# A change to a kernel

A Trainium2 kernel in Tile. Each change is traced through the code before it is run; then its result is given, and at the end why.

## The inputs

From the reference program:

~~~python
D_MODEL = 1024
BATCH = 1
SEQ = 256
DEPTH = 2
GRID_W = 64
HEAD_DIM = 64
BLOCK = 128
A_HEADS = 8
A_KV = 2
B_HEADS = 8
B_KV = 2
WINDOW = 128
C_HEADS = 16
NA_ROWS = 8
NA_COLS = 16
MEM_LEN = 256
M_HEADS = 4
M_HEAD_DIM = 128
MEM_W = M_HEADS * M_HEAD_DIM
REL_BUCKETS = 32
REL_MAX_DIST = 128
ROPE_THETA = 10000.0
EPS = 1e-6
MIX_EVEN = A_HEADS * HEAD_DIM + B_HEADS * HEAD_DIM + MEM_W
MIX_ODD = C_HEADS * HEAD_DIM + MEM_W
SPLIT_EVEN = [A_HEADS * HEAD_DIM, A_KV * HEAD_DIM, A_KV * HEAD_DIM,
              B_HEADS * HEAD_DIM, B_KV * HEAD_DIM, B_KV * HEAD_DIM,
              MEM_W, MIX_EVEN]
SPLIT_ODD = [C_HEADS * HEAD_DIM, C_HEADS * HEAD_DIM, C_HEADS * HEAD_DIM,
             MEM_W, MIX_ODD]
IN_EVEN = sum(SPLIT_EVEN)
IN_ODD = sum(SPLIT_ODD)
N_EVEN = (DEPTH + 1) // 2
N_ODD = DEPTH // 2
DEPTH_2 = 1
ATT_WIDTH = D_MODEL // 2
N_ATT_HEADS = ATT_WIDTH // HEAD_DIM
CONV_WIDTH = D_MODEL - ATT_WIDTH
CONV_K = 3
N_MEM_HEADS = 4
D_FF = 4 * D_MODEL
def setup_inputs(seed=0):
    out = dict(first_inputs(seed))
    for name, value in second_inputs(seed + 1).items():
        if name != "x":
            out[name + "_2"] = value
    return out
def setup_inputs(seed=0):
    import zlib
    import numpy as np
    out = dict(_drawn_inputs(seed))
    spreads = {}
    factors = {'norm_gain': 3.595,
     'mem_norm_gain': 8.0,
     'q_norm_a': 8.0,
     'k_norm_a': 8.0,
     'sink_b': 8.0,
     'g_mix_2': 3.605,
     'g_attn_out_2': 8.0,
     'g_conv_out_2': 8.0,
     'g_xattn_2': 8.0,
     'g_mem_2': 8.0,
     'g_mlp_2': 5.023,
     'g_final_2': 2.737}
    for name, (base, spread) in spreads.items():
        noise = np.random.default_rng([zlib.crc32(name.encode()), seed]).standard_normal(out[name].shape)
        drawn = base * np.exp(spread * noise) if base else spread * noise
        out[name] = __import__('jax').numpy.asarray(drawn.astype(out[name].dtype))
    for name, factor in factors.items():
        out[name] = (out[name] * factor).astype(out[name].dtype)
    return out
~~~

## The kernel

This version passes the check below. Parts that the changes do not touch are left out, as marked.

~~~python
import math
from collections import deque
from contextlib import ExitStack
import numpy as np
import concourse.bass as bass
import concourse.tile as tile
from concourse import mybir
F32 = mybir.dt.float32
F32R = mybir.dt.float32r
AF = mybir.ActivationFunctionType
ALU = mybir.AluOpType
AX = mybir.AxisListType
P = 128
S = 256
D = 1024
KT = D // P
EPS = 1e-6
NEG = -1e30
GAIN_ROWS = {"norm0": 0, "norm1": 8, "memn": 16, "mix": 24, "attn": 32, "conv": 36,
             "xattn": 40, "mem2": 48, "mlp": 56, "convw": 64}
N_GAIN_ROWS = 76
C_ID, C_COS, C_SIN, C_DIL, C_COL, C_END = 0, 128, 256, 384, 640, 704
class Kernel:
    def __init__(self, ctx, tc, a, out):
        self.tc, self.nc, self.a, self.out = tc, tc.nc, a, out
        pool = lambda name, bufs, **k: ctx.enter_context(tc.tile_pool(name=name, bufs=bufs, **k))
        self.base = pool("base", 1)
        self.wp = pool("wp", 4)
        self.wk = pool("wk", 2)
        self.bp = pool("bp", SLOTS)
        self.ps = pool("ps", 2, space=bass.MemoryType.PSUM)
        self.dr = pool("dr", 1, space=bass.MemoryType.DRAM)
        self.n = 0
        self.bg = deque()
        self.credit = 0.0
        self.rate = 0.0
    def name(self, s):
        self.n += 1
        return f"{s}_{self.n}"
    def psum(self, tag, shape=None):
        bufs = {"mm": 4, "sc": 2, "at": 2}[tag]
        return self.ps.tile(shape or [P, 2, S], F32, tag=tag, name=self.name(tag), bufs=bufs)
    def slot(self, shape, name, dtype=F32R):
        return self.bp.tile(shape, dtype, tag="b4", name=self.name(name), bufs=SLOTS)
    def work(self, tag, shape, bufs, dtype=F32):
        return self.wk.tile(shape, dtype, tag=tag, name=self.name(tag), bufs=bufs)
    def later(self, tag, step):
        self.bg.append((tag, step))
    def pace(self):
        self.credit = min(self.credit + self.rate, 2.0)
        while self.credit >= 1.0 and self.bg:
            self.credit -= 1.0
            self.step()
    def flush(self, tag):
        while any(t == tag for t, _ in self.bg):
            self.step()
    def step(self):
        f = self.bg.popleft()[1]
        if f:
            f()
    def consts(self):
        nc, a = self.nc, self.a
        self.x = self.base.tile([P, 2, D], F32, name="x")
        self.c = self.base.tile([P, C_END], F32, name="cst")
        for c in range(2):
            cs = slice(c * 512, (c + 1) * 512)
            nc.sync.dma_start(self.x[:, :, cs], a["x"][0, :, cs].rearrange("(t p) d -> p t d", p=P))
        rows = self.work("p", [N_GAIN_ROWS, P], PB)
        nc.scalar.dma_start(self.c[:, :P], a["const"][:, :P])
        nc.scalar.dma_start(rows, a["gains"])
        nc.scalar.dma_start(self.c[:, P:], a["const"][:, P:])
        self.mhalf = self.base.tile([P, 8], F32, name="mhalf")
        nc.gpsimd.memset(self.mhalf, -0.5)
        self.ones = self.base.tile([P, 1], F32, name="ones")
        nc.gpsimd.memset(self.ones, 1.0)
        self.ident = self.c[:, C_ID:C_ID + P]
        gp = self.psum("at")
        nc.tensor.transpose(gp[:, 0, :N_GAIN_ROWS], rows, self.ident[:N_GAIN_ROWS, :N_GAIN_ROWS])
        self.g = self.base.tile([P, N_GAIN_ROWS], F32, name="gT")
        nc.vector.tensor_copy(self.g, gp[:, 0, :N_GAIN_ROWS])
    def gcol(self, key, k):
        r = GAIN_ROWS[key] + k
        return self.g[:, r:r + 1]
    def rope_tables(self):
        nc, a = self.nc, self.a
        gq = self.base.tile([P, 2, 64], F32, name="gq")
        for i, key in enumerate(("q_norm_a", "k_norm_a")):
            nc.scalar.dma_start(gq[:, i, :], a[key].to_broadcast([P, 64]))
        cos = self.c[:, C_COS:C_COS + 128].rearrange("p (t f) -> p t f", t=2)
        sin = self.c[:, C_SIN:C_SIN + 128].rearrange("p (t f) -> p t f", t=2)
        tab = self.base.tile([P, 2, 2, 2, 64], F32, name="ropetab")
        for i in range(2):
            for t in range(2):
                nc.gpsimd.tensor_tensor(tab[:, i, 0, t, :], cos[:, t, :], gq[:, i, :], ALU.mult)
                gv = gq[:, i, :].rearrange("p (h b c) -> p h b c", h=2, b=2)
                sv = sin[:, t, :].rearrange("p (h b c) -> p h b c", h=2, b=2)
# ... lines 97 to 100 left out
    def window_bias(self):
        nc, a = self.nc, self.a
        self.sink = self.base.tile([P, 2, 8], F32, name="sink")
        nc.scalar.dma_start(self.sink[:, 0, :], a["sink_b"].to_broadcast([P, 8]))
        nc.gpsimd.tensor_scalar(self.sink[:, 1, :], self.sink[:, 0, :], -1.0, None, ALU.mult)
        rb = self.base.tile([33, 8], F32, name="rb")
# ... lines 107 to 112 left out
        nc.tensor.matmul(uf[:8, :], rb, oh, start=True, stop=True)
        us = self.work("tanh", [8, 512], 2)
        nc.scalar.activation(us, uf[:8, :], AF.Copy, scale=-1.0)
        self.wb = self.dr.tile([8, 512], F32, name="wb")
        nc.scalar.dma_start(self.wb, us)
    def load(self, w, r0, nk, c0, n):
        raw = self.wp.tile([P, nk, n], F32, tag="raw", name=self.name("raw"), bufs=3)
        self.nc.sync.dma_start(raw, w[r0:r0 + nk * P, c0:c0 + n].rearrange("(k p) c -> p k c", p=P))
        return raw
    def split(self, src):
        shape = list(src.shape)
        h = self.wp.tile(shape, F32R, tag="wh", name=self.name("wh"), bufs=4)
        l = self.wp.tile(shape, F32R, tag="wl", name=self.name("wl"), bufs=4)
        with self.tc.high_priority(offset=BOOST):
            self.nc.scalar.activation(h, src, AF.Copy)
            self.nc.vector.tensor_tensor(l, src, h.bitcast(F32), ALU.subtract)
        return h, l
    def mm3(self, out, sh, sl, mh, ml, start, stop):
        nc = self.nc
        nc.tensor.matmul(out, sh, mh, start=start, stop=False)
        nc.tensor.matmul(out, sh, ml, start=False, stop=False)
        nc.tensor.matmul(out, sl, mh, start=False, stop=stop)
    def proj_t(self, w, c0, hT, n=256, tag="mm"):
        raw = self.load(w, 0, KT, c0, n)
        po = self.psum(tag)
        for f in range(n // P):
            wh, wl = self.split(raw[:, :, f * P:(f + 1) * P])
            for k in range(KT):
                self.mm3(po[:, f, :], wh[:, k, :], wl[:, k, :], hT(0, k), hT(1, k), k == 0, k == KT - 1)
                if k % 4 == 3:
                    self.pace()
        return po[:, :n // P, :]
    def proj_n(self, pieces, nk, n, hT, banks=None, start=True, stop=True):
        nc = self.nc
        po = banks or [self.psum("mm", [P, 512]) for _ in range(2)]
        for k0, view in pieces:
            wh, wl = self.split(view)
            for t in range(2):
                ts = slice(t * P, (t + 1) * P)
                for j in range(view.shape[1]):
                    k = k0 + j
                    o = po[t][:, :n]
                    xh, xl = hT(0, k)[:, ts], hT(1, k)[:, ts]
                    nc.tensor.matmul(o, xh, wh[:, j, :], start=start and k == 0, stop=False)
                    nc.tensor.matmul(o, xh, wl[:, j, :], start=False, stop=False)
                    nc.tensor.matmul(o, xl, wh[:, j, :], start=False, stop=stop and k == nk - 1)
                self.pace()
        return po
    def wide(self, w, r0, nk, c0, n=512):
        per = 1024 // n
        for k0 in range(0, nk, 4):
            raw = self.load(w, r0 + k0 * P, 4, c0, n)
            for j in range(0, 4, per):
                yield k0 + j, raw[:, j:j + per, :]
    def square_sums(self, src, c, ms):
        for t in range(2):
            junk = self.work("p", [P, 512], PB)
            v = src[:, t, c * 512:(c + 1) * 512]
            if t:
                self.nc.vector.tensor_tensor_reduce(out=junk, in0=v, in1=v, scale=1.0 / D, scalar=0.0, op0=ALU.mult,
                                                    op1=ALU.add, accum_out=ms[:, c, t:t + 1])
            else:
                self.nc.scalar.activation(junk, v, AF.Square, scale=1.0 / 32.0, accum_out=ms[:, c, t:t + 1])
    def rstd(self, ms):
        nc = self.nc
        r = self.work("rstd", [P, 2], 4)
        nc.vector.scalar_tensor_tensor(r, ms[:, 0, :], EPS, ms[:, 1, :], ALU.add, ALU.add)
        nc.gpsimd.tensor_tensor(r, r, self.mhalf[:, :2], ALU.pow)
        return r
    def norm_t(self, src, key, ms=None, scaled=True):
        nc = self.nc
        if scaled:
            if ms is None:
                ms = self.work("ms", [P, 2, 2], 4)
                for c in range(2):
                    self.square_sums(src, c, ms)
            r = self.rstd(ms)
        tiles = [[None, None], [None, None]]
        for c in range(2):
            xn = src[:, :, c * 512:(c + 1) * 512]
            if scaled:
                xn = self.slot([P, 2, 512], "xn", F32)
                for t in range(2):
                    nc.vector.tensor_scalar(xn[:, t, :], src[:, t, c * 512:(c + 1) * 512], r[:, t:t + 1], None,
                                            ALU.mult)
            for l in range(2):
                tiles[l][c] = self.slot([P, 4, S], "hT")
            for k2 in range(2):
                pt = self.psum("at" if k2 else "sc")
                for j in range(2):
                    k = 2 * k2 + j
                    for t in range(2):
                        nc.tensor.transpose(pt[:, j, t * P:(t + 1) * P], xn[:, t, k * P:(k + 1) * P], self.ident)
                for j in range(2):
                    k = 2 * k2 + j
                    g = self.gcol(key, 4 * c + k)
                    h, l = tiles[0][c][:, k, :], tiles[1][c][:, k, :]
                    nc.scalar.activation(h, pt[:, j, :], AF.Copy, scale=g)
                    nc.vector.scalar_tensor_tensor(l, pt[:, j, :], g, h.bitcast(F32), ALU.mult, ALU.subtract)
        return lambda l, k: tiles[l][k // 4][:, k % 4, :]
    def norm_nat(self, gain, ms, after=None):
        nc = self.nc
        gb = self.slot([P, D], "gb", F32)
        nc.gpsimd.dma_start(gb, gain.rearrange("(o d) -> o d", o=1).to_broadcast([P, D]))
        r = self.rstd(ms)
        for c in range(2):
            cs = slice(c * 512, (c + 1) * 512)
            for t in range(2):
                nc.vector.scalar_tensor_tensor(self.x[:, t, cs], self.x[:, t, cs], r[:, t:t + 1], gb[:, cs],
                                               ALU.mult, ALU.mult)
            if after:
                after(c)
    def mem_norm(self, tag, src, key):
        nc = self.nc
        halves = [self.slot([P, 2, 512], "memraw", F32) for _ in range(2)]
        ms = self.work("ms", [P, 2, 2], 4)
        for c in range(2):
            nc.scalar.dma_start(halves[c], src[0, :, c * 512:(c + 1) * 512].rearrange("(t p) c -> p t c", p=P))
        def squares(c):
            for t in range(2):
                junk = self.work("p", [P, 512], PB)
                nc.scalar.activation(junk, halves[c][:, t, :], AF.Square, scale=1.0 / 32.0,
                                     accum_out=ms[:, c, t:t + 1])
        def scale():
            r = self.rstd(ms)
            for c in range(2):
                for t in range(2):
                    nc.vector.tensor_scalar(halves[c][:, t, :], halves[c][:, t, :], r[:, t:t + 1], None, ALU.mult)
        for step in (lambda: squares(0), lambda: squares(1), scale, None, None):
            self.later(tag, step)
        return self.turns(tag, halves, key)
    def norm_later(self, tag, key, ms, idle):
        nc = self.nc
        halves = [None, None]
        def scale():
            r = self.rstd(ms)
            for c in range(2):
                halves[c] = self.slot([P, 2, 512], "xn", F32)
                for t in range(2):
                    nc.vector.tensor_scalar(halves[c][:, t, :], self.x[:, t, c * 512:(c + 1) * 512], r[:, t:t + 1],
                                            None, ALU.mult)
        for step in [scale] + [None] * idle:
            self.later(tag, step)
        return self.turns(tag, halves, key)
    def turns(self, tag, halves, key):
        nc = self.nc
        tiles = [[None, None], [None, None]]
        def turn(c, k2):
            if k2 == 0:
                for l in range(2):
                    tiles[l][c] = self.slot([P, 4, S], "mT")
            pt = self.psum("at")
            for j in range(2):
                k = 2 * k2 + j
                for t in range(2):
                    nc.tensor.transpose(pt[:, j, t * P:(t + 1) * P], halves[c][:, t, k * P:(k + 1) * P], self.ident)
            for j in range(2):
                k = 2 * k2 + j
                g = self.gcol(key, 4 * c + k)
                h, l = tiles[0][c][:, k, :], tiles[1][c][:, k, :]
                nc.scalar.activation(h, pt[:, j, :], AF.Copy, scale=g)
                nc.vector.scalar_tensor_tensor(l, pt[:, j, :], g, h.bitcast(F32), ALU.mult, ALU.subtract)
        for c in range(2):
            for k2 in range(2):
                self.later(tag, lambda c=c, k2=k2: turn(c, k2))
        return lambda l, k: tiles[l][k // 4][:, k % 4, :]
    def hilo(self, h, l, po, scale=1.0):
        nc = self.nc
        nc.scalar.activation(h, po, AF.Copy, scale=scale)
        if scale == 1.0:
            nc.vector.tensor_tensor(l, po, h.bitcast(F32), ALU.subtract)
        else:
            nc.vector.scalar_tensor_tensor(l, po, scale, h.bitcast(F32), ALU.mult, ALU.subtract)
    def q_stack(self, po, scale):
        nc = self.nc
        q = self.slot([P, 4, S], "qs")
        qv = q.rearrange("p (r e) s -> p r e s", e=2)
        lo, up = slice(0, 64), slice(64, 128)
        for e, own, other in ((0, lo, up), (1, up, lo)):
            nc.scalar.activation(qv[own, :, e, :], po[own], AF.Copy, scale=scale)
            nc.vector.scalar_tensor_tensor(qv[other, :, e, :], po[own], scale, qv[own, :, e, :].bitcast(F32),
                                           ALU.mult, ALU.subtract)
        return q
    def k_stack(self, po, pairs=2):
        nc = self.nc
        if pairs == 2:
            ks = [self.slot([P, 4, S], "ks") for _ in range(2)]
        else:
            k = self.slot([P, 2, 2, S], "ks")
            ks = [k[:, 0], k[:, 1]]
        kv = [t.rearrange("p (r e) s -> p r e s", e=2) for t in ks]
        lo, up = slice(0, 64), slice(64, 128)
        for e, own, other in ((0, lo, up), (1, up, lo)):
            nc.scalar.activation(kv[0][own, :, e, :], po[own], AF.Copy)
            nc.vector.tensor_tensor(kv[1][own, :, e, :], po[own], kv[0][own, :, e, :].bitcast(F32), ALU.subtract)
            for l in range(2):
                nc.gpsimd.dma_start(kv[l][other, :, e, :], kv[l][own, :, e, :])
        return ks
    def v_pairs(self, po):
        nc = self.nc
        tiles = [[self.slot([P, 4, 192], "vp") for _ in range(2)] for _ in range(2)]
        for k in range(2):
            for l in range(2):
                nc.gpsimd.memset(tiles[l][k][:, :, 64:128].bitcast(F32), 0.0)
            src = po[k].rearrange("p (r e c) -> p r e c", e=2, c=64)
            h, l = (tiles[l][k].rearrange("p r (b c) -> p r b c", c=64)[:, :, 0::2, :] for l in range(2))
            nc.scalar.activation(h, src, AF.Copy)
            nc.vector.tensor_tensor(l, src, h.bitcast(F32), ALU.subtract)
        return tiles
    def scores_stacked(self, q, kh, kl, spans):
        nc = self.nc
        sc = self.psum("sc")
        for t, (k0, n) in enumerate(spans):
            o = sc[:, t, :n]
            nc.tensor.matmul(o, q[:, t * P:(t + 1) * P], kh[:, k0:k0 + n], start=True, stop=False)
            nc.tensor.matmul(o, q[:, t * P:(t + 1) * P], kl[:, k0:k0 + n], start=False, stop=True)
        return sc
    def scores_full(self, parts):
        sc = self.psum("sc")
        for t in range(2):
            ts = slice(t * P, (t + 1) * P)
            for i, (qh, ql, kh, kl) in enumerate(parts):
                self.mm3(sc[:, t, :], qh[:, ts], ql[:, ts], kh, kl, i == 0, i == len(parts) - 1)
        return sc
    def softmax(self, sc, bias=None, sink=None, causal=False):
        nc = self.nc
        n = [P, S] if causal else [S, S]
        p = self.work("p", [P, 2, S], PB)
        st = self.work("st", [P, 8], 8)
        nmax, ssum, rinv = st[:, 0:2], st[:, 2:4], st[:, 4:6]
        if bias is None:
            nc.vector.tensor_reduce(nmax, sc, AX.X, ALU.max, negate=True)
            src, sign = sc, 1.0
        else:
            for t in range(2):
                nc.vector.tensor_tensor_reduce(out=p[:, t, :n[t]], in0=sc[:, t, :n[t]], in1=bias[t], scale=1.0,
                                               scalar=-NEG, op0=ALU.add, op1=ALU.min, accum_out=nmax[:, t:t + 1])
            if sink is not None:
                nc.vector.tensor_scalar(nmax, nmax, sink[1], None, ALU.min)
            src, sign = p, -1.0
        for t in range(2):
            nc.scalar.activation(p[:, t, :n[t]], src[:, t, :n[t]], AF.Exp, bias=nmax[:, t:t + 1], scale=sign,
                                 accum_out=ssum[:, t:t + 1])
        if sink is not None:
            es = st[:, 6:8]
            nc.scalar.activation(es, nmax, AF.Exp, bias=sink[0])
            nc.vector.tensor_tensor(ssum, ssum, es, ALU.add)
        nc.vector.reciprocal(rinv, ssum)
        return p, rinv
    def weights(self, p, rinv, causal=False):
        nc = self.nc
        n = [P, S] if causal else [S, S]
        pt = self.psum("at")
        ph = self.work("ph", [P, 2, S], PH, F32R)
        pl = self.work("pl", [P, 2, S], PH, F32R)
        for t in range(2):
            nc.vector.tensor_scalar(p[:, t, :n[t]], p[:, t, :n[t]], rinv[:, t:t + 1], None, ALU.mult)
            for k in range(n[t] // P):
                nc.tensor.transpose(pt[:, k, t * P:(t + 1) * P], p[:, t, k * P:(k + 1) * P], self.ident)
        if causal:
            for k in range(2):
                self.hilo(ph[:, k, k * P:], pl[:, k, k * P:], pt[:, k, k * P:])
        else:
            self.hilo(ph, pl, pt)
        return ph, pl
    def pv_pair(self, w0, w1, v0, v1, causal=False):
        nc = self.nc
        po = self.psum("at")
        o = po[:, 0, :]
        first = True
        for e, (w, v) in enumerate(((w0, v0), (w1, v1))):
            ph, pl = w
            for k in range(2):
                q = slice(P, S) if causal and k else slice(0, S)
                last = e == 1 and k == 1
                nc.tensor.matmul(o[:, q], v(0, k), ph[:, k, q], start=first, stop=False)
# ... lines 389 to 392 left out
    def gate_tile(self, w, c0, hT):
        nc = self.nc
        g = self.slot([P, 4, S], "gate", F32)
        for i in range(2):
            po = self.proj_t(w, c0 + i * 256, hT)
            th = self.work("tanh", [P, 2, S], 2)
            nc.scalar.activation(th, po, AF.Tanh, scale=0.5)
            nc.vector.scalar_tensor_tensor(g[:, 2 * i:2 * i + 2, :], th, 1.0, po, ALU.add, ALU.mult)
        return g
    def gated(self, y, f, o, g):
        nc = self.nc
        t = self.work("y", [P, S], 2)
        nc.vector.scalar_tensor_tensor(t, o, 0.5, g[:, f, :], ALU.mult, ALU.mult)
        nc.scalar.activation(y[0][:, f, :], t, AF.Copy)
        nc.vector.tensor_tensor(y[1][:, f, :], t, y[0][:, f, :].bitcast(F32), ALU.subtract)
    def y_tiles(self):
        return [self.slot([P, 4, S], "y" + s) for s in "hl"]
    def out_proj(self, w, r0, y, scale=None, after=None):
        nc = self.nc
        for c in range(2):
            cs = slice(c * 512, (c + 1) * 512)
            po = self.proj_n(self.wide(w, r0, 4, c * 512), 4, 512, lambda l, k: y[l][:, k, :])
            for t in range(2):
                xv = self.x[:, t, cs]
                if scale is None:
                    nc.vector.tensor_tensor(xv, po[t], xv, ALU.add)
                else:
                    nc.vector.scalar_tensor_tensor(xv, po[t], scale[:, t:t + 1], xv, ALU.mult, ALU.add)
            if after:
                after(c)
    def sums(self):
        ms = self.work("ms", [P, 2, 2], 4)
        return ms, lambda c: self.square_sums(self.x, c, ms)
    def mem_k(self, w, memT):
        mk = [self.slot([P, 4, S], "mk") for s in "hl"]
        for i in range(2):
            po = self.proj_t(w, i * 256, memT)
            self.hilo(mk[0][:, 2 * i:2 * i + 2, :], mk[1][:, 2 * i:2 * i + 2, :], po)
        return mk
    def mem_v(self, w, c0, memT):
        mv = [self.slot([P, 2, 512], "mv") for s in "hl"]
        po = self.proj_n(self.wide(w, 0, KT, c0), KT, 512, memT)
        for k in range(2):
            self.hilo(mv[0][:, k, :], mv[1][:, k, :], po[k])
        return mv
    def mem_q(self, w, c0, hT):
        qm = [self.slot([P, 4, S], "qm") for s in "hl"]
        for i in range(2):
            po = self.proj_t(w, c0 + i * 256, hT)
            self.hilo(qm[0][:, 2 * i:2 * i + 2, :], qm[1][:, 2 * i:2 * i + 2, :], po, 128.0 ** -0.5)
        return qm
    def steps(self, tag, first, second, third, n, every):
        for i in range(n + LAG[0] + LAG[1]):
            if i < n:
                self.later(tag, lambda i=i: first(i))
            j = i - LAG[0]
            if 0 <= j < n:
                self.later(tag, lambda j=j: second(j))
            k = j - LAG[1]
            if 0 <= k < n and k % every == every - 1:
                self.later(tag, lambda k=k: third(k // every))
    def mem_heads(self, tag, qm, mk, mv, out):
        ps, ws = {}, {}
        def first(h):
            ps[h] = self.softmax(self.scores_full([(qm[0][:, h, :], qm[1][:, h, :], mk[0][:, h, :], mk[1][:, h, :])]))
        def second(h):
            ws[h] = self.weights(*ps.pop(h))
        def third(h):
            ph, pl = ws.pop(h)
            po = self.psum("at")
            hs = slice(h * P, (h + 1) * P)
            for k in range(2):
                self.mm3(po[:, 0, :], mv[0][:, k, hs], mv[1][:, k, hs], ph[:, k, :], pl[:, k, :], k == 0, k == 1)
            out(h, po[:, 0, :])
        self.steps(tag, first, second, third, 4, 1)
    def pair_heads(self, tag, n, scores, bias, sink, v, out, causal=False):
        ps, ws = {}, {}
        def first(h):
            ps[h] = self.softmax(scores(h), bias and bias(h), sink and sink(h), causal)
        def second(h):
            ws[h] = self.weights(*ps.pop(h), causal)
        def third(r):
            h = 2 * r
            out(r, self.pv_pair(ws.pop(h), ws.pop(h + 1), v(h), v(h + 1), causal))
        self.steps(tag, first, second, third, n, 2)
# ... lines 478 to 480 left out
        def rms(t):
            src = po[t][:, :n * 64]
            sq = self.work("tanh", [P, 512], 2)
            nc.scalar.activation(sq[:, :n * 64], src, AF.Square, scale=0.125)
            ms = self.work("rms", [P, 8], 2)
            nc.vector.tensor_reduce(ms[:, :n], sq[:, :n * 64].rearrange("p (h c) -> p h c", c=64), AX.X, ALU.add)
            rs[t] = self.work("rrs", [P, 8], 4)
            nc.gpsimd.tensor_scalar(rs[t][:, :n], ms[:, :n], EPS, None, ALU.add)
            nc.gpsimd.tensor_tensor(rs[t][:, :n], rs[t][:, :n], self.mhalf[:, :n], ALU.pow)
# ... lines 490 to 509 left out
    def pairs_t(self, zs, r0, n):
        pt = self.psum("at")
        for r in range(n):
            for t in range(2):
                self.nc.tensor.transpose(pt[:, r, t * P:(t + 1) * P], zs[t][:, (r0 + r) * P:(r0 + r + 1) * P],
                                         self.ident)
        return pt[:, :n, :]
    FULL = ((0, S), (0, S))
    def layer_even(self):
# ... lines 519 to 521 left out
        hT = self.norm_t(self.x, "norm0")
        def pieces():
            for k0 in range(0, KT, 2):
                raw = self.wp.tile([P, 2, 384], F32, tag="raw", name=self.name("raw"), bufs=3)
                rs = slice(k0 * P, (k0 + 2) * P)
                for d, c0, n in ((0, 512, 256), (256, 1408, 128)):
                    nc.sync.dma_start(raw[:, :, d:d + n], w_in[rs, c0:c0 + n].rearrange("(k p) c -> p k c", p=P))
                yield k0, raw
        self.tab = self.rope_tables()
        po = self.proj_n(pieces(), KT, 384, hT)
# ... lines 532 to 553 left out
        def vg(v, h):
            c = 0 if h % 2 else 64
            return lambda l, k: v[l][:, k, h // 4, c:c + P]
# ... lines 557 to 580 left out
        def wbias(h):
            w = self.wbias[h // 2][:, h % 2, 0:S]
            return [bass.AP(w.tensor, w.offset + 383 - j0, [list(w.ap[0]), [-1, S]]) for j0 in (P, 0)]
# ... lines 584 to 595 left out
        ms, after = self.sums()
        self.out_proj(w_out, 512, y["b"], after=after)
        return ms
    def heads8(self, tag, w_in, cq, ck, cv, hT, bias, out, causal=False, before=None):
# ... lines 600 to 605 left out
        def scores(h):
            i, j = divmod(h, 4)
            return self.scores_stacked(qs[i][:, j, :], ks[i][0][:, j, :], ks[i][1][:, j, :], spans)
        def vs(h):
            c = 64 if h % 2 else 0
            return lambda l, k: v[l][k][:, h // 2, c:c + P]
        if before:
            before()
        self.pair_heads(tag, 8, scores, bias, None, vs, out, causal)
    def layer_odd(self, ms):
        nc, a = self.nc, self.a
        w_in, w_out = a["w_in_odd"][0], a["w_out_odd"][0]
        self.rate = RATE[4]
        hT = self.norm_later("n", "norm1", ms, IDLE[0])
        mv = self.mem_v(a["w_mem_kv"][1], 512, self.memT)
        self.flush("n")
        self.rate = RATE[1]
        g, y = {}, {}
        out = lambda key: lambda f, o: self.gated(y[key], f, o, g[key])
        qm = self.mem_q(w_in, 3072, hT)
        g["m"] = self.gate_tile(w_in, 4608, hT)
# ... lines 627 to 630 left out
        def biases(gi):
            e = {}
            def bias(h):
                hh = 8 * gi + h
                if h % 4 == 0:
                    raw = self.slot([P, 4, 220], "rpbraw", F32)
                    for rl in range(2):
                        nc.gpsimd.dma_start(raw[rl * 64:(rl + 1) * 64],
                                            bass.AP(rpb.tensor, rpb.offset + hh * 465 + 76 + 31 * rl,
                                                    [[1, 64], [465, 4], [1, 220]]))
                    for j in range(4):
                        if j % 2 == 0:
                            e[h + j] = self.slot([P, 2, 6, 64], "rpbe", F32)
                        e[h + j] = e[h + j - j % 2]
                        w = bass.AP(raw.tensor, raw.offset + 220 * j + 218, [list(raw.ap[0]), [-31, 6], [-1, 64]])
                        nc.gpsimd.tensor_tensor(e[h + j][:, j % 2], col.unsqueeze(1).to_broadcast([P, 6, 64]), w,
                                                ALU.subtract)
                b = e[h][:, h % 2].rearrange("p j c -> p (j c)")
                return [b[:, 128:384], b[:, 0:256]]
            return bias
        self.mem2T = self.mem_norm("mem2", a["mem_2"], "mem2")
        for gi in range(2):
            key = f"c{gi}"
            y[key] = self.y_tiles()
            def gate(key=key, gi=gi):
                g[key] = self.gate_tile(w_in, 3584 + 512 * gi, hT)
            self.heads8(key, w_in, 512 * gi, 1024 + 512 * gi, 2048 + 512 * gi, hT, biases(gi), out(key), before=gate)
            if gi == 0:
                self.flush("m")
                self.out_proj(w_out, 1024, y["m"])
        self.flush("c0")
        self.out_proj(w_out, 0, y["c0"])
        self.k2 = [self.mem_k(a["w_kv_mem_2"], self.mem2T)]
        self.flush("c1")
        ms, after = self.sums()
        self.out_proj(w_out, 512, y["c1"], after=after)
        ms2, after = self.sums()
        self.later("n", lambda: self.norm_nat(a["final_norm_gain"], ms, after))
        return ms2
    def token_rms(self, sq):
        nc = self.nc
        s = self.work("y", [P, S], 2)
        nc.vector.tensor_reduce(s, sq.rearrange("p r s -> p s r"), AX.X, ALU.add)
        po = self.psum("at")
        for t in range(2):
            nc.tensor.matmul(po[:, 0, t:t + 1], s[:, t * P:(t + 1) * P], self.ones, start=True, stop=True)
        r = self.work("rstd", [P, 2], 4)
        nc.vector.tensor_scalar(r, po[:, 0, 0:2], EPS, None, ALU.add)
        nc.gpsimd.tensor_tensor(r, r, self.mhalf[:, :2], ALU.pow)
        return r
    def mixer(self, ms):
        nc, a = self.nc, self.a
        w_in, w_out = a["w_in_2"], a["w_out_2"]
        inv = 1.0 / math.sqrt(512.0)
        mem2T = self.mem2T
        self.rate = RATE[5]
        hT = self.norm_later("n", "mix", ms, IDLE[1])
        self.k2.append(self.mem_k(a["w_kv_mem_2"][:, 512:], mem2T))
        self.flush("n")
        self.rate = RATE[2]
        dil = self.c[:, C_DIL:C_DIL + 256]
        b = [dil[:, 128:256], dil]
        m, sq = {}, {}
        for key in ("attn", "conv"):
            m[key] = self.y_tiles()
            sq[key] = self.slot([P, 4, S], "sq", F32)
        def finish(key, f, o):
            gc = self.gcol(key, f)
            h, l = (t[:, f, :] for t in m[key])
            nc.scalar.activation(h, o, AF.Copy, scale=gc)
            nc.vector.scalar_tensor_tensor(l, o, gc, h.bitcast(F32), ALU.mult, ALU.subtract)
            nc.scalar.activation(sq[key][:, f, :], o, AF.Square, scale=inv)
        self.heads8("d", w_in, 0, 512, 1024, hT, lambda h: b, lambda f, o: finish("attn", f, o), True)
        for i in range(2):
            cgp = self.proj_t(w_in, 2048 + 256 * i, hT)
            cg = self.work("tanh", [P, 2, S + 2], 2)
            nc.scalar.copy(cg[:, :, :S], cgp)
            xcp = self.proj_t(w_in, 2560 + 256 * i, hT)
            u = self.work("tanh", [P, 2, S + 2], 2)
            nc.gpsimd.memset(u[:, :, 0:2], 0.0)
            nc.vector.tensor_tensor(u[:, :, 2:], xcp, cg[:, :, :S], ALU.mult)
            bgp = self.proj_t(w_in, 1536 + 256 * i, hT)
            for f in range(2):
                ff = 2 * i + f
                acc = self.work("y", [P, S], 2)
                tap = lambda j: self.gcol("convw", 4 * j + ff)
                nc.vector.tensor_scalar(acc, u[:, f, 0:S], tap(0), None, ALU.mult)
                for j in (1, 2):
                    nc.vector.scalar_tensor_tensor(acc, u[:, f, j:j + S], tap(j), acc, ALU.mult, ALU.add)
                cv = self.work("y", [P, S], 2)
                nc.vector.tensor_tensor(cv, bgp[:, f, :], acc, ALU.mult)
                finish("conv", ff, cv)
        rc = self.token_rms(sq["conv"])
        self.out_proj(w_out, 512, [t for t in m["conv"]], rc)
        self.flush("d")
        ra = self.token_rms(sq["attn"])
        ms, after = self.sums()
        self.out_proj(w_out, 0, m["attn"], ra, after)
        return ms
    def cross(self, ms):
        nc, a = self.nc, self.a
        self.rate = RATE[6]
        hT = self.norm_later("n", "xattn", ms, IDLE[2])
        self.v2 = [self.mem_v(a["w_kv_mem_2"], D, self.mem2T), None]
        self.flush("n")
        self.rate = RATE[3]
        y = [self.y_tiles(), self.y_tiles()]
        qs, ps, ws = {}, {}, {}
        def first(h):
            q, kk, f0 = qs.pop(h), self.k2[h // 2], 2 * (h % 2)
            ps[h] = self.softmax(self.scores_full([(q[:, 0, f, :], q[:, 1, f, :], kk[0][:, f0 + f, :],
                                                    kk[1][:, f0 + f, :]) for f in range(2)]))
        def second(h):
            ws[h] = self.weights(*ps.pop(h))
        def third(h):
            f0 = 2 * (h % 2)
            ph, pw = ws.pop(h)
            po = self.psum("at")
            vh, vl = self.v2[h // 2]
            for f in range(2):
                fs = slice(P * (f0 + f), P * (f0 + f + 1))
                for k in range(2):
                    self.mm3(po[:, f, :], vh[:, k, fs], vl[:, k, fs], ph[:, k, :], pw[:, k, :], k == 0, k == 1)
            yh, yl = (t[:, f0:f0 + 2, :] for t in y[h // 2])
            self.hilo(yh, yl, po)
        for h in range(4):
            if h == 2:
                self.v2[1] = self.mem_v(a["w_kv_mem_2"], D + 512, self.mem2T)
            po = self.proj_t(a["w_q_mem_2"], 256 * h, hT)
            q = self.slot([P, 2, 2, S], "q2")
            self.hilo(q[:, 0], q[:, 1], po, 1.0 / 16.0)
            qs[h] = q
            self.later(f"x{h // 2}", lambda h=h: first(h))
            self.later(f"x{h // 2}", lambda h=h: second(h))
            self.later(f"x{h // 2}", lambda h=h: third(h))
        self.flush("x0")
        self.out_proj(a["w_o_mem_2"], 0, y[0])
        self.flush("x1")
        ms, after = self.sums()
        self.out_proj(a["w_o_mem_2"], 512, y[1], after=after)
        return ms
    def mlp(self, ms):
        nc, a = self.nc, self.a
        hT = self.norm_t(self.x, "mlp", None, False)
        r = self.rstd(ms)
        r2 = self.work("rstd", [P, 2], 4)
        nc.vector.tensor_tensor(r2, r, r, ALU.mult)
        acc = [[self.psum("mm", [P, 512]) for _ in range(2)] for _ in range(2)]
        ms, after = self.sums()
        NS = 8
        gb = self.slot([P, D], "gb", F32)
        nc.gpsimd.dma_start(gb, a["g_final_2"].rearrange("(o d) -> o d", o=1).to_broadcast([P, D]))
        xg = [self.slot([P, 2, 512], "xg", F32) for _ in range(2)]
        def up(s):
            t = self.y_tiles()
            for i in range(2):
                po = self.proj_t(a["w_up_2"], 512 * s + 256 * i, hT, tag="sc" if i else "at")
                r = self.work("tanh", [P, 2, S], 2)
                nc.scalar.activation(r, po, AF.Relu)
                q = self.work("p", [P, 2, S], PB)
                nc.scalar.activation(q, r, AF.Square)
                self.hilo(t[0][:, 2 * i:2 * i + 2, :], t[1][:, 2 * i:2 * i + 2, :], q)
            return t
        def down(s, t):
            for c in range(2):
                self.proj_n(self.wide(a["w_down_2"], 512 * s, 4, 512 * c), 4, 512, lambda l, k: t[l][:, k, :],
                            banks=acc[c], start=s == 0, stop=s == NS - 1)
                if s == NS - 1:
                    for tt in range(2):
                        xv = self.x[:, tt, 512 * c:512 * c + 512]
                        nc.vector.scalar_tensor_tensor(xv, acc[c][tt], r2[:, tt:tt + 1], xv, ALU.mult, ALU.add)
                    after(c)
                    for tt in range(2):
                        cs = slice(512 * c, 512 * c + 512)
                        nc.vector.tensor_tensor(xg[c][:, tt, :], self.x[:, tt, cs], gb[:, cs], ALU.mult)
        t = up(0)
        for s in range(NS):
            t2 = up(s + 1) if s + 1 < NS else None
            down(s, t)
            t = t2
        r = self.rstd(ms)
        for c in range(2):
            for tt in range(2):
                v = xg[c][:, tt, :]
                if tt:
                    nc.scalar.activation(v, v, AF.Copy, scale=r[:, tt:tt + 1])
                else:
                    nc.vector.tensor_scalar(v, v, r[:, tt:tt + 1], None, ALU.mult)
                nc.sync.dma_start(self.out[0, tt * P:(tt + 1) * P, 512 * c:512 * c + 512], v)
    def run(self, upto=99):
        a = self.a
        self.consts()
        ms = self.layer_even()
        if upto > 1:
            ms = self.layer_odd(ms)
        if upto > 2:
            ms = self.mixer(ms)
        if upto > 3:
            ms = self.cross(ms)
        def store(c):
            cs = slice(512 * c, 512 * c + 512)
            self.nc.sync.dma_start(self.out[0, :, cs].rearrange("(t p) d -> p t d", p=P), self.x[:, :, cs])
        if upto > 4:
            self.mlp(ms)
        else:
            for c in range(2):
                store(c)
BOOST = 100
LAG = (2, 2)
SLOTS = 25
PB = 4
PH = 4
IDLE = [1, 1, 1]
RATE = [0.8, 0.8, 0.8, 0.8, 1.0, 1.0, 1.0]
# ... lines 845 to 851 left out
    cr, sr, cc, sc = (fn(x.astype(np.float64)).astype(f) for x in (ar, ac) for fn in (np.cos, np.sin))
# ... lines 853 to 860 left out
    mult = ((d >= 0) & (d <= 128)).astype(int) + ((d >= 0) & (d % 4 == 0)) + ((d >= 0) & (d % 16 == 0))
# ... lines 862 to 864 left out
    cs = np.clip(qc - 8, 0, 48)
# ... lines 866 to 879 left out
def gain_rows(given):
    names = ["norm_gain", "mem_norm_gain", "g_mix_2", "g_attn_out_2", "g_conv_out_2", "g_xattn_2", "g_mem_2", "g_mlp_2",
             "conv_w_2"]
    return np.concatenate([np.asarray(given[n]).reshape(-1, P) for n in names])
def reversed_tables(rpb):
    return np.ascontiguousarray(rpb.reshape(16, 465)[:, ::-1])
_INS = ["x", "mem", "norm_gain", "mem_norm_gain", "w_in_even", "w_out_even", "q_norm_a", "k_norm_a", "sink_b",
# ... lines 887 to 889 left out
def kernel(**inputs):
# ... lines 891 to 898 left out
    for n, v in given.items():
        arrays[f"in_{n}_dram"] = v
        args[n] = nc.dram_tensor(f"in_{n}_dram", v.shape, mybir.dt.from_np(v.dtype), kind="ExternalInput").ap()
    out = nc.dram_tensor("out_0_dram", (1, S, D), F32, kind="ExternalOutput").ap()
# ... lines 903 to 907 left out
~~~

## The check

Each version is built for the chip and then run in the instruction-level simulator with its race detector on. The run must end, and the outputs must be finite and agree with the reference within bounds. A version can fail by a data race, a semaphore race, a deadlock, NaN or inf, wrong values, a read of memory that it has not written, or a refusal by the build. The simulator fills memory that was never written with NaN and refuses most reads of bytes that still belong to an earlier tile. Tile gives a tile its slot at its first write; tiles of one tag take their slots in the order in which the code first writes them, while other ready work may be reordered; a deadlock over slots is found when the kernel is built.

## Change 1, to the kernel above

~~~diff
--- before.py
+++ after.py
@@ -38,8 +38,7 @@
         self.n += 1
         return f"{s}_{self.n}"
     def psum(self, tag, shape=None):
-        bufs = {"mm": 4, "sc": 2, "at": 2}[tag]
-        return self.ps.tile(shape or [P, 2, S], F32, tag=tag, name=self.name(tag), bufs=bufs)
+                return self.ps.tile(shape or [P, 2, S], F32, tag=tag, name=self.name(tag), bufs=4)
     def slot(self, shape, name, dtype=F32R):
         return self.bp.tile(shape, dtype, tag="b4", name=self.name(name), bufs=SLOTS)
     def work(self, tag, shape, bufs, dtype=F32):
@@ -167,7 +166,7 @@
     def square_sums(self, src, c, ms):
         for t in range(2):
             junk = self.work("p", [P, 512], PB)
-            v = src[:, t, c * 512:(c + 1) * 512]
+            v = src[:, t, :]
             if t:
                 self.nc.vector.tensor_tensor_reduce(out=junk, in0=v, in1=v, scale=1.0 / D, scalar=0.0, op0=ALU.mult,
                                                     op1=ALU.add, accum_out=ms[:, c, t:t + 1])
@@ -185,7 +184,7 @@
             if ms is None:
                 ms = self.work("ms", [P, 2, 2], 4)
                 for c in range(2):
-                    self.square_sums(src, c, ms)
+                    self.square_sums(src[:, :, c * 512:(c + 1) * 512], c, ms)
             r = self.rstd(ms)
         tiles = [[None, None], [None, None]]
         for c in range(2):
@@ -198,7 +197,7 @@
             for l in range(2):
                 tiles[l][c] = self.slot([P, 4, S], "hT")
             for k2 in range(2):
-                pt = self.psum("at" if k2 else "sc")
+                pt = self.psum("at")
                 for j in range(2):
                     k = 2 * k2 + j
                     for t in range(2):
@@ -210,18 +209,36 @@
                     nc.scalar.activation(h, pt[:, j, :], AF.Copy, scale=g)
                     nc.vector.scalar_tensor_tensor(l, pt[:, j, :], g, h.bitcast(F32), ALU.mult, ALU.subtract)
         return lambda l, k: tiles[l][k // 4][:, k % 4, :]
-    def norm_nat(self, gain, ms, after=None):
+    def norm_twice(self, tag, gain, key, idle):
         nc = self.nc
         gb = self.slot([P, D], "gb", F32)
         nc.gpsimd.dma_start(gb, gain.rearrange("(o d) -> o d", o=1).to_broadcast([P, D]))
-        r = self.rstd(ms)
-        for c in range(2):
+        halves = [self.slot([P, 2, 512], "xg", F32) for _ in range(2)]
+        ms, ms2 = (self.work("ms", [P, 2, 2], 4) for _ in range(2))
+        def after(c):
             cs = slice(c * 512, (c + 1) * 512)
+            self.square_sums(self.x[:, :, cs], c, ms)
             for t in range(2):
-                nc.vector.scalar_tensor_tensor(self.x[:, t, cs], self.x[:, t, cs], r[:, t:t + 1], gb[:, cs],
-                                               ALU.mult, ALU.mult)
-            if after:
-                after(c)
+                nc.vector.tensor_tensor(halves[c][:, t, :], self.x[:, t, cs], gb[:, cs], ALU.mult)
+            self.square_sums(halves[c], c, ms2)
+        def scale():
+            r = self.rstd(ms)
+            v = self.work("rstd", [P, 2], 4)
+            nc.vector.tensor_tensor(v, ms2[:, 0, :], ms2[:, 1, :], ALU.add)
+            r2 = self.work("rstd", [P, 2], 4)
+            nc.vector.tensor_tensor(r2, r, r, ALU.mult)
+            nc.vector.tensor_tensor(r2, r2, v, ALU.mult)
+            nc.vector.tensor_scalar(r2, r2, EPS, None, ALU.add)
+            nc.gpsimd.tensor_tensor(r2, r2, self.mhalf[:, :2], ALU.pow)
+            nc.vector.tensor_tensor(r2, r2, r, ALU.mult)
+            for c in range(2):
+                for t in range(2):
+                    nc.scalar.activation(self.x[:, t, c * 512:(c + 1) * 512], halves[c][:, t, :], AF.Copy,
+                                         scale=r[:, t:t + 1])
+                    nc.vector.tensor_scalar(halves[c][:, t, :], halves[c][:, t, :], r2[:, t:t + 1], None, ALU.mult)
+        for step in [scale] + [None] * idle:
+            self.later(tag, step)
+        return after, self.turns(tag, halves, key)
     def mem_norm(self, tag, src, key):
         nc = self.nc
         halves = [self.slot([P, 2, 512], "memraw", F32) for _ in range(2)]
@@ -321,14 +338,14 @@
         return tiles
     def scores_stacked(self, q, kh, kl, spans):
         nc = self.nc
-        sc = self.psum("sc")
+        sc = self.psum("at")
         for t, (k0, n) in enumerate(spans):
             o = sc[:, t, :n]
             nc.tensor.matmul(o, q[:, t * P:(t + 1) * P], kh[:, k0:k0 + n], start=True, stop=False)
             nc.tensor.matmul(o, q[:, t * P:(t + 1) * P], kl[:, k0:k0 + n], start=False, stop=True)
         return sc
     def scores_full(self, parts):
-        sc = self.psum("sc")
+        sc = self.psum("at")
         for t in range(2):
             ts = slice(t * P, (t + 1) * P)
             for i, (qh, ql, kh, kl) in enumerate(parts):
@@ -422,7 +439,7 @@
                 after(c)
     def sums(self):
         ms = self.work("ms", [P, 2, 2], 4)
-        return ms, lambda c: self.square_sums(self.x, c, ms)
+        return ms, lambda c: self.square_sums(self.x[:, :, c * 512:(c + 1) * 512], c, ms)
     def mem_k(self, w, memT):
         mk = [self.slot([P, 4, S], "mk") for s in "hl"]
         for i in range(2):
@@ -662,11 +679,9 @@
         self.out_proj(w_out, 0, y["c0"])
         self.k2 = [self.mem_k(a["w_kv_mem_2"], self.mem2T)]
         self.flush("c1")
-        ms, after = self.sums()
+        after, hT = self.norm_twice("n", a["final_norm_gain"], "mix", IDLE[1])
         self.out_proj(w_out, 512, y["c1"], after=after)
-        ms2, after = self.sums()
-        self.later("n", lambda: self.norm_nat(a["final_norm_gain"], ms, after))
-        return ms2
+        return hT
     def token_rms(self, sq):
         nc = self.nc
         s = self.work("y", [P, S], 2)
@@ -678,13 +693,12 @@
         nc.vector.tensor_scalar(r, po[:, 0, 0:2], EPS, None, ALU.add)
         nc.gpsimd.tensor_tensor(r, r, self.mhalf[:, :2], ALU.pow)
         return r
-    def mixer(self, ms):
+    def mixer(self, hT):
         nc, a = self.nc, self.a
         w_in, w_out = a["w_in_2"], a["w_out_2"]
         inv = 1.0 / math.sqrt(512.0)
         mem2T = self.mem2T
         self.rate = RATE[5]
-        hT = self.norm_later("n", "mix", ms, IDLE[1])
         self.k2.append(self.mem_k(a["w_kv_mem_2"][:, 512:], mem2T))
         self.flush("n")
         self.rate = RATE[2]
@@ -784,7 +798,7 @@
         def up(s):
             t = self.y_tiles()
             for i in range(2):
-                po = self.proj_t(a["w_up_2"], 512 * s + 256 * i, hT, tag="sc" if i else "at")
+                po = self.proj_t(a["w_up_2"], 512 * s + 256 * i, hT, tag="at")
                 r = self.work("tanh", [P, 2, S], 2)
                 nc.scalar.activation(r, po, AF.Relu)
                 q = self.work("p", [P, 2, S], PB)
~~~

### Trace

1. The diff, hunk by hunk.
   - `psum`: every tag gets `bufs=4`; the lone body line is indented deeper.
   - `square_sums`: `v = src[:, t, :]`, so callers must pass a 512-column view.
   - `norm_t`: passes `src[:, :, c * 512:(c + 1) * 512]`; its PSUM tile takes tag "at" for both `k2`.
   - `norm_nat` becomes `norm_twice`: tag "b4" tiles `gb` and two `halves`, two "ms" tiles, three "rstd" tiles; it queues `scale`, idles and `turns` in `self.bg`, and returns `after` and an `hT` function.
   - `scores_stacked`, `scores_full`: tag "sc" becomes "at".
   - `sums`: passes a sliced `self.x`.
   - `layer_odd`: calls `norm_twice` before the last `out_proj`; returns `hT`.
   - `mixer`: takes `hT`; its `norm_later` call goes.
   - `mlp.up`: tag "at" for both halves.

2. `psum`. A function body of one line at 16 columns followed by `def slot` at 4 is valid Python. A default tile [P, 2, 256] fp32 is 2 KiB per partition, one bank; `[P, 512]` is also one bank. Before: 4 + 2 + 2 = 8 banks. After: "mm" 4 + "at" 4 = 8. A surviving `psum("sc")` would make 12. The printed uses (`norm_t`, `scores_stacked`, `scores_full`, `up`) are all renamed. The allocation of `uf` in `window_bias` and parts of `layer_even` are left out, so their tags cannot be read. On the printed lines the total is exactly 8.

3. Could merging "sc" into "at" make a slot cycle? `first` holds one tile until the exponentials have read it (with a bias, until `tensor_tensor_reduce` has copied it into `p`), and its next consumer takes no second "at" tile before that. `weights` takes one, and `hilo` releases it. `pv_pair` and `third` take one, which the `out` callback (in `cross`, `hilo`) releases. Each holder's readers need no later "at" tile, so four rotating slots drain. In `up`, each `po` is read by the Relu and released.

4. `square_sums` shapes. `src[:, :, c*512:(c+1)*512]` is [P, 2, 512], and `v` is [P, 512], equal to `junk`. `halves[c]` is [P, 2, 512] as well. Both scales come to 1/1024: `1.0 / D` in the reduce, and (1/32)² in the Square. The printed callers agree with the new meaning.

5. The arithmetic of `norm_twice`, assuming its inputs are there. `halves` = x·g, `r` = (mean x² + EPS)^-0.5, `v` = mean (x·g)². The final norm is x·g·r, with mean square r²·v, so `r2` = (r²·v + EPS)^-0.5 · r is the right factor on x·g. `self.x` is set to `halves`·r before `halves` is scaled in place. The formula holds. The Pool operations touch only SBUF tiles; `r`, `v`, `r2` are three of four "rstd" buffers.

6. Question: who writes `ms`, `ms2` and `halves`, and does that come before `scale` reads them in code order? The writers are only in `after(c)`: `self.square_sums(self.x[:, :, cs], c, ms)`, `nc.vector.tensor_tensor(halves[c][:, t, :], ...)`, `self.square_sums(halves[c], c, ms2)`. `out_proj` calls `after(c)` only at the end of each `c`, after `proj_n` has returned. The reader `scale` is queued inside `norm_twice`, by `for step in [scale] + [None] * idle: self.later(tag, step)`, before `out_proj` is entered.

7. Does anything pop the queue during that `out_proj`? `proj_n` runs `self.pace()` once per `t` per piece. For `wide(w, r0, 4, c * 512)`, `n` = 512, `per` = 1024 // 512 = 2; `k0` takes only 0 and `j` takes 0 and 2, so two pieces. Two pieces times two `t` is four calls to `pace` per `c`, all four before `after(0)`.

8. The queue at entry. `self.flush("c1")` steps until no "c1" entry is left. The queue is first in, first out, and the printed code queues "mem2" before the "c1" heads, so those older entries are popped ahead of them. On the printed lines `self.bg` is then empty, and `norm_twice` puts in `scale`, one `None` (IDLE[1] = 1) and four turns. `heads8` is partly left out, but the flush would have to leave several entries behind to protect `scale`.

9. The credit. `layer_odd` set `self.rate = RATE[1]` = 0.8. Let the starting credit be q, at least 0. With q = 0:
   - `pace` 1 gives 0.8, no step.
   - `pace` 2 gives 1.6, `scale` is popped, 0.6 remains.
   - `pace` 3 gives 1.4, the `None` is popped, 0.4 remains.
   - `pace` 4 gives 1.2, `turn(0, 0)` is popped, 0.2 remains.

   With q at 0.2 or more `scale` is popped at the first call. Even the slowest case runs `scale` and the first transpose turn inside `proj_n` for `c` = 0, before `after(0)`. The `c` = 1 trip then has four more paces, so the remaining turns go out before `after(1)`.

10. Could the scheduler repair this? Tile tracks dependencies from the access history of the traced instructions. When `scale` is traced, `ms` has no writer, so `nc.vector.scalar_tensor_tensor(r, ms[:, 0, :], EPS, ms[:, 1, :], ALU.add, ALU.add)` has no write to wait for; the later `square_sums` becomes a write after a read. Reordering cannot move it ahead. `ms2` and `halves` are the same: `nc.scalar.activation(self.x[...], halves[c][:, t, :], ...)` reads a tile nothing has written. The earlier code avoided this: it queued `norm_nat` and `norm_later` after `out_proj` had returned, when both `after` calls had been traced. The new call site drops that order.

11. What the read meets. Tile gives `ms` its slot at its first write, and here a read comes first, so the tile has no data, and perhaps no address. Bytes from that tag's slots either were never written or belong to an earlier "ms" tile, which the simulator refuses. Behind it lies another fault: `self.x` would be overwritten from unwritten `halves` before the `out_proj` addition for `c` = 0. That is met later.

12. Remaining places. `mixer(self, hT)` matches `ms = self.layer_odd(ms)` followed by `self.mixer(ms)`, which now carries the function. `self.flush("n")` empties the turns before `hT` is used there. The "b4" sum cannot be formed because `heads8` is partly left out. `gb` is a broadcast DMA into SBUF, in the same form as the removed one.

13. Weighing. The early read of `ms` follows from the printed `pace`, `later`, `proj_n` and `out_proj`, and holds for any starting credit. NaN would be a consequence of that read rather than the first event, and a build complaint about an unallocated tile is a lesser possibility. The forecast is a failure by a read of memory that was never written, `ms` in `rstd` called from `scale`.

Verdict before the run: it reads memory that it has not written, or goes out of bounds (chance of passing: 4 in 100).

### Result

The version read memory that it had not written, or went out of bounds.

~~~text
RuntimeError: Attempt to read data for sbuf tensor ms_814_4748 (id: 638) accessed memory that's potentially conflicting with
  - ms_3_88 (line 45, 
~~~

## Trying a fix

Steps 6 to 11 found it. The refused tensor `ms_814_4748` (id 638) is an "ms" tile read by `scale`; its bytes conflict with earlier tile `ms_3_88`, whose line 45 is `work`'s return; the message is cut there. Queueing must follow `out_proj`, which traces the writers.

~~~diff
--- before.py
+++ after.py
@@ -237,7 +237,9 @@
                                          scale=r[:, t:t + 1])
                     nc.vector.tensor_scalar(halves[c][:, t, :], halves[c][:, t, :], r2[:, t:t + 1], None, ALU.mult)
-        for step in [scale] + [None] * idle:
-            self.later(tag, step)
-        return after, self.turns(tag, halves, key)
+        def queue():
+            for step in [scale] + [None] * idle:
+                self.later(tag, step)
+            return self.turns(tag, halves, key)
+        return after, queue
     def mem_norm(self, tag, src, key):
         nc = self.nc
@@ -680,7 +682,7 @@
         self.k2 = [self.mem_k(a["w_kv_mem_2"], self.mem2T)]
         self.flush("c1")
-        after, hT = self.norm_twice("n", a["final_norm_gain"], "mix", IDLE[1])
+        after, queue = self.norm_twice("n", a["final_norm_gain"], "mix", IDLE[1])
         self.out_proj(w_out, 512, y["c1"], after=after)
-        return hT
+        return queue()
     def token_rms(self, sq):
         nc = self.nc
~~~

Both `after` calls now write `ms`, `ms2` and `halves` before `scale` can be popped, and `flush("n")` in `mixer` still empties the turns before `hT` is used. Three "b4" tiles are live through `out_proj`, and the merged "at" tag keeps four banks. The new order of slots could hide a deadlock, since parts of `heads8` are left out, but the live tiles look well under 25. A pass is likely. Chance of passing: 90 in 100.

The patched version passed the check.

The pass confirms that tracing both `after` calls before `scale` is queued cures the fault; the patched version was not run on a chip. It gives up popping `scale` and the turns during `out_proj`, and keeps the rest of the change. "Three "b4" tiles are live through `out_proj`" is false: of the new ones only `gb` is, as each of `halves` takes its slot in `after(c)`; `y["c1"]` and `mem2T` hold others.

## Why change 1 failed

Rule, from the code: a step queued with `later` may be traced at any following `pace` or `flush`, so its inputs' writers must be traced before it can be popped: before it is queued, ahead of it in the queue, or before the next `pace` or `flush`. Before the change `norm_nat` was queued after `out_proj` had returned.

A chip's results would be wrong too (inferred, not run): by the code, `self.x` would be overwritten from stale `halves`, scaled by stale statistics.

The trace in hindsight. Steps 6 to 10 decided it; of these, steps 7 to 9 hold.

False, step 6: "The writers are only in `after(c)`". `scale` also writes `halves[c]` in place with `nc.vector.tensor_scalar`, after reading it.

Incomplete, step 10: "when both `after` calls had been traced" is true of the calls in `out_proj`, but it explains the safety of `norm_nat` only. `norm_later` was queued while `norm_nat`, which writes its `ms2`, was itself still in the queue; it was safe because `norm_nat` stood ahead of it.

The result settles step 11's "never written or belong to an earlier "ms" tile": an older tile. It also settles step 13's possible build complaint: the run reached the read. Steps 2, 8 and 12 left doubts on omitted lines; the patched version keeps those PSUM tags and passes, and the refused read settles the doubt of step 8.

Step 11's second fault, `self.x` overwritten from unwritten `halves`, is absent from the patched version, since `queue()` follows both `after` calls.

To carry over. When a change queues deferred steps from a helper called earlier than before, count the `pace` and `flush` calls between queueing and the last write that the steps need of every tile they read, and check that all those writes are traced before the steps can be popped.
